# A change to a kernel

A Trainium2 kernel in Tile. Each change is traced through the code before it is run; then its result is given, and at the end why.

## The inputs

From the reference program:

~~~python
D_MODEL = 1024
BATCH = 1
SEQ = 2048
DEPTH = 1
DEC_BATCH = 8
DEC_SEQ = 8
PAST_LEN = 4096
PAGE_SIZE = 128
HEAD_DIM = 64
D_ATTN = D_MODEL // 2
D_RWKV = D_MODEL - D_ATTN
N_HEADS = D_ATTN // HEAD_DIM
N_KV_HEADS = 2
GQA_GROUP = N_HEADS // N_KV_HEADS
D_KV = N_KV_HEADS * HEAD_DIM
WINDOW = 128
BLOCK = 128
ROPE_THETA = 10000.0
RWKV_HEADS = D_RWKV // HEAD_DIM
D_DECAY_LORA = 32
D_A_LORA = 32
D_GATE_LORA = 96
D_SHIFT = 3 * D_RWKV + D_DECAY_LORA + D_A_LORA + D_GATE_LORA
D_IN = D_ATTN + 2 * D_KV + D_SHIFT
D_FF = 2816
CONV_W = 3
RMS_EPS = 1e-6
GN_EPS = 64e-5
NEG_INF = -1e30
kernel_name = "hymba_swa_sink_rwkv7_convffn_step"
_drawn_inputs = setup_inputs
def setup_inputs(seed: int = 0) -> dict:
    key = jax.random.key(seed)
    ks = jax.random.split(key, 32)
    nrm = lambda i, shape, s: jax.random.normal(ks[i], shape, jnp.float32) * s
    unif = lambda i, shape, lo, hi: jax.random.uniform(ks[i], shape, jnp.float32, lo, hi)
    L = DEPTH
    return {
        "x_prompt": nrm(0, (BATCH, SEQ, D_MODEL), 1.0),
        "x_sample": nrm(1, (DEC_BATCH, DEC_SEQ, D_MODEL), 1.0),
        "cache_k_win": nrm(2, (L, DEC_BATCH, WINDOW, N_KV_HEADS, HEAD_DIM), 1.0),
        "cache_v_win": nrm(3, (L, DEC_BATCH, WINDOW, N_KV_HEADS, HEAD_DIM), 1.0),
        "state_shift": nrm(4, (L, DEC_BATCH, D_SHIFT), 1.0),
        "state_wkv": nrm(5, (L, DEC_BATCH, RWKV_HEADS, HEAD_DIM, HEAD_DIM), 0.3),
        "state_conv": nrm(6, (L, DEC_BATCH, CONV_W - 1, D_FF), 1.0),
        "g_pre_mix": 1.0 + nrm(7, (L, D_MODEL), 0.05),
        "w_in": nrm(8, (L, D_MODEL, D_IN), D_MODEL ** -0.5),
        "attn_sinks": nrm(9, (L, N_HEADS), 0.5),
        "mu_shift": unif(10, (L, D_SHIFT), 0.0, 1.0),
        "w0": unif(11, (L, D_RWKV), -1.5, 1.5),
        "w_decay_up": nrm(12, (L, D_DECAY_LORA, D_RWKV), 0.1),
        "a0": nrm(13, (L, D_RWKV), 0.1),
        "w_a_up": nrm(14, (L, D_A_LORA, D_RWKV), 0.1),
        "w_g_up": nrm(15, (L, D_GATE_LORA, D_RWKV), D_GATE_LORA ** -0.5),
        "k_k": 0.85 + nrm(16, (L, D_RWKV), 0.05),
        "k_a": 1.0 + nrm(17, (L, D_RWKV), 0.05),
        "r_k": nrm(18, (L, RWKV_HEADS, HEAD_DIM), 0.1),
        "gn_w": 1.0 + nrm(19, (L, D_RWKV), 0.05),
        "gn_b": nrm(20, (L, D_RWKV), 0.01),
        "w_out": nrm(21, (L, D_MODEL, D_MODEL), D_MODEL ** -0.5),
        "g_post_mix": 1.0 + nrm(22, (L, D_MODEL), 0.05),
        "g_pre_ffn": 1.0 + nrm(23, (L, D_MODEL), 0.05),
        "w_ffn_in": nrm(24, (L, D_MODEL, 2 * D_FF), D_MODEL ** -0.5),
        "conv_w": nrm(25, (L, CONV_W, D_FF), CONV_W ** -0.5),
        "conv_b": nrm(26, (L, D_FF), 0.01),
        "w_ffn_out": nrm(27, (L, D_FF, D_MODEL), D_FF ** -0.5),
        "g_post_ffn": 1.0 + nrm(28, (L, D_MODEL), 0.05),
    }
def setup_inputs(seed=0):
    import zlib
    import numpy as np
    out = dict(_drawn_inputs(seed))
    spreads = {}
    factors = {'attn_sinks': 8.0, 'k_k': 4.585, 'gn_b': 7.68, 'conv_b': 8.0}
    for name, (base, spread) in spreads.items():
        noise = np.random.default_rng([zlib.crc32(name.encode()), seed]).standard_normal(out[name].shape)
        drawn = base * np.exp(spread * noise) if base else spread * noise
        out[name] = __import__('jax').numpy.asarray(drawn.astype(out[name].dtype))
    for name, factor in factors.items():
        out[name] = (out[name] * factor).astype(out[name].dtype)
    return out
~~~

## The kernel

This version passes the check below. Parts that the changes do not touch are left out, as marked.

~~~python
import math
from contextlib import ExitStack
import numpy as np
import concourse.bass as bass
import concourse.tile as tile
from concourse import mybir
F32 = mybir.dt.float32
F32R = mybir.dt.float32r
I32 = mybir.dt.int32
AF = mybir.ActivationFunctionType
ALU = mybir.AluOpType
AX = mybir.AxisListType
PSUM = bass.MemoryType.PSUM
DRAM = bass.MemoryType.DRAM
D = 1024
KT = 8
HD = 64
NH = 8
WIN = 128
DB = 8
DS = 8
NS = DB * DS
FF = 2816
NF = FF // 128
DSH = 1696
RMS_EPS = 1e-6
GN_EPS = 64e-5
T = 256
CH = 64
NC_ = T // CH
TW = T + NS
NB = T // 128
CDEC = math.exp(-0.5)
NEG = -1e30
UW, GT, GW = 288, 512, 512 + NS
XB, WB, WA, WC, XT = 11, 3, 2, 5, 6
V_MU, V_W0, V_A0, V_KK, V_KA, V_RK, V_GW, V_GB, V_GPRE = 0, 14, 18, 22, 26, 30, 34, 38, 42
NV = 50
def newton(v, out, src, scale, eps, tmp):
    x, t = tmp
    v.tensor_scalar(out=x, in0=src, scalar1=scale, scalar2=eps, op0=ALU.mult, op1=ALU.add)
    v.tensor_scalar(out=out.bitcast(I32), in0=x.bitcast(I32), scalar1=1, scalar2=None, op0=ALU.arith_shift_right)
    v.tensor_scalar(out=out.bitcast(I32), in0=out.bitcast(I32), scalar1=-1.0, scalar2=float(0x5F3759DF), op0=ALU.mult, op1=ALU.add)
    for _ in range(3):
        v.tensor_tensor(out=t, in0=out, in1=out, op=ALU.mult)
        v.scalar_tensor_tensor(out=t, in0=t, scalar=-0.5, in1=x, op0=ALU.mult, op1=ALU.mult)
        v.scalar_tensor_tensor(out=out, in0=t, scalar=1.5, in1=out, op0=ALU.add, op1=ALU.mult)
def rsqrt(nc, pool, out, src, scale, eps, n, p, tag="nr"):
    newton(nc.vector, out, src, scale, eps, [pool.tile([128, 8], F32, tag=tag, name=f"nr{i}", bufs=2)[:p, :n] for i in range(2)])
def groups(seq):
    return [(t0, min(GT, seq - t0) + (NS if t0 + GT >= seq else 0), t0 + GT >= seq) for t0 in range(0, seq, GT)]
def units(n):
    m = (n + UW - 1) // UW
    return [(i * (n // m), n // m) for i in range(m)]
class Seg:
    BUFS = {"k": 4}
    SHARED = {"v", "bv", "e", "arbk"}
    def __init__(self, c0, n, nb, nl, cl, sfx, scanm, prev, nxt):
        self.c0, self.n, self.nb, self.nl, self.cl, self.sfx = c0, n, nb, nl, cl, sfx
        self.scanm, self.prev, self.next = scanm, prev, nxt
class TagPools:
    def __init__(self, pools):
        self.pools = pools
    def tile(self, shape, dt, tag, **kw):
        return self.pools[tag].tile(shape, dt, tag=tag, **kw)
class Pools:
    EARLY = {"k", "r", "e1", "h", "ls0", "ls1", "cosT", "sinT", "dg", "rb", "e"}
    MID = {"q", "kx", "vt", "s", "pT", "sm"}
    def __init__(self, *pools):
        self.pools = pools
    def tile(self, shape, dt, tag, **kw):
        late, mid, early = self.pools
        return (early if tag in self.EARLY else mid if tag in self.MID else late).tile(shape, dt, tag=tag, **kw)
class Mixer:
    def __init__(self, tc, nc, a, seq, oT, pools):
        self.tc, self.nc, self.a, self.seq, self.oT = tc, nc, a, seq, oT
        self.cp, self.sp, self.pp, self.dp = pools
        self.mp = self.sp
        self.gps = ExitStack()
        self.gp = self.gps.enter_context(tc.tile_pool(name="gp", bufs=2))
        self.banks = {}
        self.k_prev = None
        self.v_prev = None
        self.consts()
    def t2(self, name, w=512, p=128, dt=F32, tag="t2", bufs=None):
        t = self.sp.tile([128, w], dt, tag=tag, name=name, **({"bufs": bufs} if bufs else {}))
        return t if p == 128 else t[:p]
    def b4(self, shape, name, tag):
        return self.sp.tile(shape, F32, tag=tag, name=name, bufs={"G": 4, "s": 2, "Gs": 1, "st": 4}[tag])
    def ps(self, name, tag="wk"):
        tag = self.banks.get(tag, tag)
        return self.pp.tile([128, 512], F32, tag=tag, name=name, bufs={"gm": 2, "in": 1, "at": 2, "wk": 2, "py": 1}[tag])
    def mixed(self, t0, n):
        g = min(t0 // GT, len(self.oT) - 1)
        return self.oT[g][:, :, t0 - GT * g:t0 - GT * g + n]
    def rsqrt(self, out, src, scale, eps, n, p=128, tag="nr"):
        rsqrt(self.nc, self.sp, out, src, scale, eps, n, p, tag)
    def consts(self):
        nc, cp, a = self.nc, self.cp, self.a
        for n, shape in (("vec", [128, NV]), ("ident", [128, 128]), ("ones", [128, 128])):
            t = cp.tile(shape, F32, name=n)
# ... lines 102 to 105 left out
        self.omu = cp.tile([128, 14], F32, name="omu")
        v.tensor_scalar(out=self.omu, in0=vec[:, V_MU:V_MU + 14], scalar1=-1.0, scalar2=1.0, op0=ALU.mult, op1=ALU.add)
        self.hw0 = cp.tile([128, 4], F32, name="hw0")
        v.tensor_scalar(out=self.hw0, in0=vec[:, V_W0:V_W0 + 4], scalar1=0.5, scalar2=None, op0=ALU.mult)
        self.ha0 = cp.tile([128, 4], F32, name="ha0")
        v.tensor_scalar(out=self.ha0, in0=vec[:, V_A0:V_A0 + 4], scalar1=0.5, scalar2=None, op0=ALU.mult)
        self.hkk = cp.tile([128, 4], F32, name="hkk")
        v.tensor_scalar(out=self.hkk, in0=vec[:, V_KK:V_KK + 4], scalar1=0.5, scalar2=None, op0=ALU.mult)
        self.hka = cp.tile([128, 4], F32, name="hka")
        v.tensor_scalar(out=self.hka, in0=vec[:, V_KA:V_KA + 4], scalar1=0.5, scalar2=None, op0=ALU.mult)
        self.oka = cp.tile([128, 4], F32, name="oka")
        v.tensor_scalar(out=self.oka, in0=vec[:, V_KA:V_KA + 4], scalar1=-0.5, scalar2=1.0, op0=ALU.mult, op1=ALU.add)
        self.scanm = cp.tile([128, TW], F32, name="scanm")
# ... lines 119 to 121 left out
        self.carry = cp.tile([128, 14, 1], F32, name="carry")
        nc.gpsimd.memset(self.carry, 0.0)
        self.nshift = cp.tile([128, 14, 8], F32, name="nshift")
        nc.gpsimd.memset(self.nshift, 0.0)
        self.S = []
        for i in range(2):
            s = cp.tile([128, 4, 128], F32, name=f"S{i}")
# ... lines 129 to 131 left out
    def more_consts(self):
        nc, cp, a = self.nc, self.cp, self.a
        for n, shape in (("sel", [128, 32]), ("blockones", [128, 128]),
                         ("wkmask", [128, 128]), ("amask", [128, 256]), ("sink", [128, 8]), ("g_up", [96, 512]),
                         ("smask", [128, 128]), ("samask", [128, 160]), ("ssink", [128, 2]), ("sshift", [128, 14, 8])):
            t = cp.tile(shape, F32, name=n)
            nc.sync.dma_start(out=t, in_=a[n])
            setattr(self, n, t)
    def stacks(self):
        nc, cp, a = self.nc, self.cp, self.a
# ... lines 142 to 146 left out
        for j in range(2):
            w = cp.tile([96, 512], F32R, name=f"lw{j}")
# ... lines 149 to 155 left out
        self.sel2 = cp.tile([40, 512], F32R, name="sel2")
        self.d2 = cp.tile([40, TW], F32R, name="d2")
# ... lines 158 to 161 left out
    def stack(self, t, s, j):
        nc = self.nc
        x = self.sp.tile([96, s.n], F32R, tag=f"ls{j}" + s.sfx, name="ls", bufs=1)
        q, o = slice(32 * j, 32 * j + 32), slice(32 - 32 * j, 64 - 32 * j)
        nc.scalar.copy(out=x[q], in_=t[q])
        nc.vector.tensor_copy(out=x[64:96], in_=t[q])
        nc.vector.tensor_tensor(out=x[o], in0=t[q], in1=x[q].bitcast(F32), op=ALU.subtract)
        return x
    def vcol(self, base, i, p=128):
        return self.vec[:p, base + i:base + i + 1]
    def prep_x(self, t0, n, c0):
        nc, sp, a = self.nc, self.sp, self.a
        xhi, xlo = self.xhi, self.xlo
        nt = (n + 127) // 128
        ss = sp.tile([128, 4], F32, tag="ss", name="ss", bufs=2)
# ... lines 177 to 183 left out
        rs = sp.tile([128, 4], F32, tag="rs", name="rs", bufs=2)
        self.rsqrt(rs[:w, :nt], ss[:w, :nt], 1.0 / D, RMS_EPS, nt, w)
        pb = self.ps("rb_ps", "in")
        for i in range(nt):
            dg = sp.tile([128, 128], F32, tag="dg", name="dg", bufs=1)
            nc.vector.tensor_scalar(out=dg[:w, :w], in0=self.ident[:w, :w], scalar1=rs[:w, i:i + 1], scalar2=None, op0=ALU.mult)
            nc.tensor.matmul(pb[:, i * 128:i * 128 + w], self.ones[:w, :], dg[:w, :w], start=True, stop=True)
        rb = self.t2("rb", w=T, tag="rb", bufs=1)
# ... lines 192 to 199 left out
    def gemm(self, src, m):
# ... lines 201 to 204 left out
        for k0 in (0, KT // 2):
            w = gp.tile([128, KT // 2, 128], F32, tag="w", name="w", bufs=6)
            nc.sync.dma_start(out=w[:, :, :m], in_=src[:, k0:k0 + KT // 2, :])
            wh = gp.tile([128, KT // 2, 128], F32R, tag="wh", name="wh", bufs=6)
            nc.scalar.copy(out=wh[:, :, :m], in_=w[:, :, :m])
            wl = gp.tile([128, KT // 2, 128], F32R, tag="wl", name="wl", bufs=6)
            nc.gpsimd.tensor_tensor(out=wl[:, :, :m], in0=w[:, :, :m], in1=wh[:, :, :m].bitcast(F32), op=ALU.subtract)
            halves.append((k0, wh, wl))
        ps = self.ps("gm", "gm")
# ... lines 214 to 221 left out
    def f(self, s, tag, name, bufs):
        own = s.sfx and tag not in Seg.SHARED
        return self.sp.tile([128, s.n], F32, tag=tag + s.sfx if own else tag, name=name + s.sfx, bufs=Seg.BUFS.get(tag, 1) if own else bufs)
    def shift(self, i, pss, tag, bufs):
        nc, sp = self.nc, self.sp
        outs = []
        m = pss[0].shape[0]
        for s, ps in zip(self.segs, pss):
            r3 = lambda t: t.rearrange("p (b l) -> p b l", l=s.nl)
            out = self.f(s, tag, tag, bufs)
            h = sp.tile([128, s.nb, s.nl + 1], F32, tag="h" + s.sfx, name="h", bufs=2)[:m]
# ... lines 233 to 241 left out
    def rwkv_inputs(self):
# ... lines 243 to 249 left out
        for s, t in zip(segs, sg):
# ... lines 251 to 253 left out
            s.EC = self.sp.tile([128, s.n // s.cl, 4], F32, tag="ec" + s.sfx, name="ec", bufs=2)
# ... lines 255 to 263 left out
        for s, ps in zip(segs, pss):
# ... lines 265 to 275 left out
    def pair_inputs(self, s, p, k, r, vt):
        nc, sp, v = self.nc, self.sp, self.nc.vector
# ... lines 278 to 281 left out
        pw, pa = pwa[:, 0:n], pwa[:, 256:256 + n]
# ... lines 283 to 289 left out
        e1 = sp.tile([128, n // s.cl, s.cl + 1], F32, tag="e1" + s.sfx, name="e1", bufs=2)
# ... lines 291 to 294 left out
        ar = sp.tile([128, n // 64, 128], F32, tag="arbk", name="ar", bufs=16)
        bk = sp.tile([128, n // 64, 128], F32, tag="arbk", name="bk", bufs=16)
# ... lines 297 to 315 left out
    def scores(self, G, ars, bks, mask):
        nc = self.nc
        pe, po = self.ps("sc_e"), self.ps("sc_o")
        for p in range(4):
            nc.tensor.matmul(pe[:, 128 * p:128 * p + 128], bks[p][0:64], ars[p][0:64], start=True, stop=True)
            nc.tensor.matmul(po[:, 128 * p:128 * p + 128], bks[p][64:128], ars[p][64:128], start=True, stop=True)
        m = mask.unsqueeze(1).to_broadcast([128, 4, 128])
        Gv = G.rearrange("p (q e) t -> p e q t", e=2)
        for i, ps in enumerate((pe, po)):
            nc.vector.tensor_tensor(out=Gv[:, i], in0=ps.rearrange("p (q t) -> p q t", t=128), in1=m, op=ALU.mult)
        return G
    def invert(self, Gs):
        nc, sp, v = self.nc, self.sp, self.nc.vector
        n = len(Gs)
        nb = n * 16
        dg = self.dp.tile([128, 1024], F32, tag="dg", name="dgr")
# ... lines 332 to 337 left out
        gb = sp.tile([128, 32, 32], F32, tag="iv", name="gb", bufs=2)
        nc.sync.dma_start(out=gb[:nb], in_=dg[:nb, :].rearrange("q (s t) -> q s t", t=32))
        tt = sp.tile([128, 32, 32], F32, tag="iv", name="tt", bufs=2)
        tmp = sp.tile([128, 256], F32, tag="ivt", name="tmp", bufs=1)
# ... lines 342 to 352 left out
        dx = self.dp.tile([128, 1024], F32, tag="dx", name="dxr")
        nc.sync.dma_start(out=dx[:nb, :], in_=xx[:nb].rearrange("q s t -> q (s t)"))
        dt = self.dp.tile([128, 1024], F32, tag="dt", name="dtr")
        nc.scalar.dma_start(out=dt[:nb, :], in_=tt[:nb].rearrange("q s t -> q (s t)"))
        for c, G in enumerate(Gs):
# ... lines 358 to 361 left out
            zt = sp.tile([64, 256], F32, tag="zt", name="zt", bufs=2)
            t11 = zt[0:32].rearrange("s (h t) -> s h t", t=32)
            nc.scalar.dma_start(out=t11, in_=dt[16 * c:16 * c + 8, :].rearrange("h (s t) -> s h t", t=32))
            pz = self.ps("pz", "wk")
# ... lines 366 to 373 left out
    def bk_tok(self, bks, name):
        nc = self.nc
        ps = self.ps("bkt")
        for p in range(4):
            nc.tensor.transpose(ps[:, 128 * p:128 * p + 128], bks[p], self.ident)
        t = self.t2(name, tag="bkt", bufs=2)
        nc.scalar.copy(out=t, in_=ps)
        return t
    def solve(self, G, uv, state):
# ... lines 383 to 396 left out
        nc.scalar.activation(out=uv[0:64], in_=pu[0:64], func=AF.Copy, scale=-1.0)
    def outputs(self, py, G, uv, state):
        nc = self.nc
        hq = [slice(64 * h, 64 * h + 64) for h in range(NH)]
        for p in range(4):
            for i, (l, r) in enumerate(state(p)):
                nc.tensor.matmul(py[:, 128 * p:128 * p + 128], l, r, start=p == 0 and i == 0, stop=False)
        for h in range(NH):
            nc.tensor.matmul(py[:, hq[h]], G[:, h, 64:128], uv[:, hq[h]], start=False, stop=h == NH - 1)
    def chain(self, s, Gs):
        nc, sp, v = self.nc, self.sp, self.nc.vector
        AR, BK, V, EC = s.AR, s.BK, s.V, s.EC
        hh = [slice(0, 64), slice(64, 128)]
# ... lines 410 to 413 left out
        for c in range(NC_):
# ... lines 415 to 428 left out
            se = sp.tile([128, 4, 64], F32, tag="se", name="se", bufs=1)
# ... lines 430 to 440 left out
                py = self.ps("py", "py")
# ... lines 442 to 445 left out
    def groupnorm(self, y, w=128):
        nc, sp, v = self.nc, self.sp, self.nc.vector
        y3 = y[:w].rearrange("q (h d) -> q h d", d=HD)
        st = sp.tile([128, 8], F32, tag="st", name="st", bufs=4)[:w]
# ... lines 450 to 452 left out
        sq = self.t2("sq", tag="rhs", bufs=2)[:w]
        nc.scalar.activation(out=sq, in_=y[:w], func=AF.Square)
        var = sp.tile([128, 8], F32, tag="st", name="var", bufs=4)[:w]
        v.tensor_reduce(out=var, in_=sq.rearrange("q (h d) -> q h d", d=HD), op=ALU.add, axis=AX.X)
        rs = sp.tile([128, 8], F32, tag="st", name="rsg", bufs=4)[:w]
        self.rsqrt(rs, var, 1.0 / HD, GN_EPS, 8, w, "nrg")
        v.tensor_tensor(out=y3, in0=y3, in1=rs.unsqueeze(2).to_broadcast([w, 8, HD]), op=ALU.mult)
    def finish(self, ys, s, t0):
        nc, v = self.nc, self.nc.vector
        n, BV, sg = s.n, s.BV, s.sg
        for p in range(0, 4, 2):
            pt, pg = self.ps("pt", "wk"), self.ps("pg", "wk")
            o = self.t2("fin", tag="rhs", bufs=2)
            o3, pt3, pg3 = [t.rearrange("q (j t) -> q j t", t=256)[:, :, 0:n] for t in (o, pt, pg)]
            for j in range(2):
                nc.tensor.matmul(pg3[:, j], self.g_up[:, 128 * (p + j):128 * (p + j) + 128], sg[0:96], start=True, stop=True)
            for j in range(2):
                for i, y in enumerate(ys):
                    w = min(128, n - 128 * i)
                    nc.tensor.transpose(pt3[:, j, 128 * i:128 * i + w], y[:w, 128 * (p + j):128 * (p + j) + 128], self.ident[:w, :w])
            for j in range(2):
                nc.scalar.activation(out=o3[:, j], in_=pt3[:, j], func=AF.Identity, scale=self.vcol(V_GW, p + j), bias=self.vcol(V_GB, p + j))
                nc.gpsimd.tensor_tensor(out=o3[:, j], in0=o3[:, j], in1=BV[p + j], op=ALU.add)
            v.tensor_tensor(out=o3, in0=o3, in1=pg3, op=ALU.mult)
            nc.sync.dma_start(out=self.mixed(t0, n)[4 + p:6 + p].rearrange("j q t -> q j t"), in_=o3)
    def qkv(self, g):
        nc, sp, a, v = self.nc, self.sp, self.a, self.nc.vector
        segs = self.segs
        for s in segs:
# ... lines 482 to 485 left out
            s.q = sp.tile([128, 4, s.n], F32, tag="q" + s.sfx, name="q", bufs=1)
# ... lines 487 to 498 left out
        for s, ps in zip(segs, self.gemm(a["w_all"][17], 128)):
# ... lines 500 to 502 left out
            s.vts = sp.tile([w, s.n // w, 128], F32, tag="vt" + s.sfx, name="vts", bufs=1 if s.sfx else 2)
# ... lines 504 to 507 left out
    def softmax(self, s, w, sink, nh, kw):
        nc, sp, v = self.nc, self.sp, self.nc.vector
        small = lambda n: sp.tile([128, 8], F32, tag="sm", name=n, bufs=10)[:w, :nh]
# ... lines 511 to 523 left out
        nc, sp, v = self.nc, self.sp, self.nc.vector
# ... lines 525 to 577 left out
    def sample_attend(self, sg):
        nc, sp, a, v = self.nc, self.sp, self.a, self.nc.vector
# ... lines 580 to 583 left out
        qs = sp.tile([128, DB, 4, DS], F32, tag="bkt", name="qs", bufs=2)
# ... lines 585 to 587 left out
        for hb in range(2):
            s = sp.tile([128, 2, 192], F32, tag="rhs", name="ssc", bufs=2)
# ... lines 590 to 619 left out
    def sample_rwkv(self, s):
        nc, sp, a, v = self.nc, self.sp, self.a, self.nc.vector
        hh = [slice(0, 64), slice(64, 128)]
        SAR, SBK, V, SEC = [t[:, 0, :] for t in s.AR], [t[:, 0, :] for t in s.BK], s.V, s.EC
        G = s.G
# ... lines 625 to 639 left out
        def masked(x):
            def state(p):
                am = sp.tile([128, DB, 64], F32, tag="rhs", name="am", bufs=2)
                nc.gpsimd.tensor_tensor(out=am, in0=SAR[p][:, x:x + 64].unsqueeze(1).to_broadcast([128, DB, 64]), in1=bm, op=ALU.mult)
                return [(am[:, b, :], sts[p][:, b, :]) for b in range(DB)]
            return state
        self.solve(G, uv, masked(0))
        py = self.ps("spy", "py")
# ... lines 648 to 650 left out
        rm = sp.tile([128, DB], F32, tag="rm", name="rm", bufs=1)
        nc.scalar.dma_start(out=rm, in_=a["rowm2"])
        for p in range(4):
# ... lines 654 to 657 left out
            sn = sp.tile([128, DB, 64], F32, tag="rhs", name="sn", bufs=2)
# ... lines 659 to 669 left out
    def sample_place(self, on):
        self.sp, self.banks = (self.tp, {"wk": "gm", "py": "in", "at": "gm"}) if on else (self.mp, {})
    def sample_scores(self, sm):
        self.tp = self.gps.enter_context(self.tc.tile_pool(name="tp", bufs=1, reuse_waits="tile", side="right"))
        self.sample_place(True)
        sm.G = self.b4([128, NH, 128], "Gs", "Gs")
        self.scores(sm.G, [t[:, 0, :] for t in sm.AR], [t[:, 0, :] for t in sm.BK], self.smask)
        self.sample_place(False)
    def sample(self, sm):
        nc, a = self.nc, self.a
        self.sample_place(True)
        self.sample_rwkv(sm)
        self.sample_attend(sm)
        pk = self.ps("pks", "at")
        nc.tensor.transpose(pk[:NS, 0:128], sm.kx, self.ident)
        ks = self.sp.tile([NS, 128], F32, tag="bm", name="ks", bufs=1)
# ... lines 686 to 690 left out
        nc.scalar.dma_start(out=a["o_shift_s"], in_=self.nshift)
        self.sample_place(False)
    def start(self, g, sample):
        gp = self.gp
        pr = Seg(0, T, 1, T, CH, "", self.scanm[:, 0:T], self.carry, self.carry)
        sm = Seg(T, NS, DB, DS, DS, "_s", self.scanm[:, T:TW], self.sshift if sample else None, self.nshift)
        self.segs = [pr, sm] if sample else [pr]
        self.xhi = gp.tile([128, KT, TW], F32R, tag="xhi", name="xhi", bufs=1)
        self.xlo = gp.tile([128, KT, TW], F32R, tag="xlo", name="xlo", bufs=1)
        self.prep_x(T * g, T, 0)
        if sample:
            self.prep_x(self.seq, NS, T)
    def group(self, g, sample, last, nxt):
# ... lines 704 to 707 left out
        if nxt:
            self.start(*nxt)
        else:
            self.gps.close()
        if sample:
            self.sample_scores(sm)
        Gs = [self.scores(self.b4([128, NH, 128], "G", "G"), [t[:, c, :] for t in pr.AR], [t[:, c, :] for t in pr.BK], self.wkmask)
              for c in range(NC_)]
        self.invert(Gs + [sm.G] if sample else Gs)
        self.attend(g, pr)
        if sample:
# ... lines 719 to 729 left out
def y_rows(y, c):
    return y[64 * (c % 2):64 * (c % 2) + 64]
def mix_phase(tc, nc, a, seq, oT):
    with tc.tile_pool(name="cp", bufs=1) as cp, tc.tile_pool(name="sp", bufs=2) as sp, tc.tile_pool(name="mp", bufs=2) as mp, \
            tc.tile_pool(name="ep", bufs=2) as ep, tc.tile_pool(name="pp", bufs=2, space=PSUM) as pp, \
            tc.tile_pool(name="dp", bufs=2, space=DRAM) as dp:
        m = Mixer(tc, nc, a, seq, oT, (cp, Pools(sp, mp, ep), pp, dp))
        ng = seq // T
        smp = [g == ng - 1 for g in range(ng)]
        m.start(0, smp[0])
        m.more_consts()
        m.stacks()
        for g in range(ng):
            m.group(g, smp[g], g == ng - 1, (g + 1, smp[g + 1]) if g + 1 < ng else None)
        m.gps.close()
class FFN:
    def __init__(self, tc, nc, a, seq, oT, x2, xn, pools):
        self.tc, self.nc, self.a, self.seq, self.oT, self.x2, self.xn = tc, nc, a, seq, oT, x2, xn
        self.cp, self.sp, self.pp = pools
        self.turn = 1
        cp = self.cp
        self.ones = cp.tile([128, 128], F32, name="fones")
        nc.scalar.dma_start(out=self.ones, in_=a["ones"])
        self.gT = cp.tile([128, 3 * KT], F32, name="gT")
        nc.scalar.dma_start(out=self.gT, in_=a["gT"])
        self.cw = cp.tile([128, NF, 4], F32, name="cw")
        nc.scalar.dma_start(out=self.cw, in_=a["cw"])
        self.sconv = cp.tile([128, NF, DB, 2], F32, name="sconv")
        nc.scalar.dma_start(out=self.sconv, in_=a["sconv"])
        self.nconv = cp.tile([128, NF, DB, 2], F32, name="nconv")
        self.zcar = cp.tile([128, NF, 2], F32, name="zcar")
        nc.gpsimd.memset(self.zcar, 0.0)
    def ps(self, name, tag, bufs):
        return self.pp.tile([128, 512], F32, tag=tag, name=name, bufs=bufs)
    def t(self, tag, bufs, w, dt=F32, width=UW):
        return self.sp.tile([128, width], dt, tag=tag, name=tag, bufs=bufs)[:, :w]
    def weights(self, src):
        nc = self.nc
        w = self.t("w", WB, D, F32, D)
        nc.sync.dma_start(out=w, in_=src)
        i = self.turn = 1 - self.turn
        wh, wl = [self.t(x + "ab"[i], (WA, WC)[i], D, F32R, D) for x in ("wh", "wl")]
        self.parts(wh, wl, w, nc.gpsimd)
        return wh, wl
    def parts(self, hi, lo, src, eng):
        self.nc.scalar.copy(out=hi, in_=src)
        eng.tensor_tensor(out=lo, in0=src, in1=hi.bitcast(F32), op=ALU.subtract)
    def square(self, acc, x, first):
        nc = self.nc
        if first:
            nc.scalar.activation(out=acc, in_=x, func=AF.Square)
        else:
            sq = self.t("sq", 2, x.shape[1])
            nc.scalar.activation(out=sq, in_=x, func=AF.Square)
            nc.gpsimd.tensor_tensor(out=acc, in0=acc, in1=sq, op=ALU.add)
    def rms(self, acc, w):
        v = self.nc.vector
        ps = self.ps("ms", "o", 4)[:, :w]
        self.nc.tensor.matmul(ps, self.ones, acc, start=True, stop=True)
        r = self.t("rb", 2, w)
        newton(v, r, ps, 1.0 / D, RMS_EPS, [self.t("nr", 2, w) for _ in range(2)])
        return r
    def mixed(self, t0, o, w, tag=("mx", KT, UW)):
        oT = self.oT[t0 // GT]
        t0 += o
        nc, a, v = self.nc, self.a, self.nc.vector
        hi, lo, m, st = [], [], [], {}
        def load():
            for k in range(KT):
                r = self.t("r", 3, w)
                nc.sync.dma_start(out=r, in_=oT[k, :, o:o + w])
                hi.append(self.t("oh", KT, w, F32R)), lo.append(self.t("ol", KT, w, F32R))
                self.parts(hi[k], lo[k], r, v)
        def product(c):
            wh, wl = self.weights(a["w_out"][c])
            ps = self.ps("mx", "o", 4)[:, :w]
            for i, (u, x) in enumerate(((wh, hi), (wh, lo), (wl, hi))):
                for k in range(KT):
                    nc.tensor.matmul(ps, u[:, 128 * k:128 * k + 128], x[k], start=i == 0 and k == 0, stop=i == 2 and k == KT - 1)
            m.append(self.t(tag[0], tag[1], w, F32, tag[2]))
            nc.scalar.copy(out=m[c], in_=ps)
            if c == 0:
                st["s"] = self.t("sa", 3, w)
            self.square(st["s"], m[c], c == 0)
        def norm():
            st["r"] = self.rms(st["s"], w)
        def residual(c0):
            if c0 == 0:
                st["s"] = self.t("sa", 3, w)
            for c in range(c0, c0 + KT // 2):
                x = self.t("xt", XT, w)
                nc.sync.dma_start(out=x, in_=a["xT"][:, c, t0:t0 + w])
                v.scalar_tensor_tensor(out=m[c], in0=m[c], scalar=self.gT[:, c:c + 1], in1=st["r"], op0=ALU.mult, op1=ALU.mult)
                v.tensor_tensor(out=m[c], in0=m[c], in1=x, op=ALU.add)
                nc.scalar.dma_start(out=self.x2[c, :, t0:t0 + w], in_=m[c])
                self.square(st["s"], m[c], c == 0)
        def store(c0):
            for c in range(c0, c0 + KT // 2):
                x = self.t("xt", XT, w)
                v.scalar_tensor_tensor(out=x, in0=m[c], scalar=self.gT[:, KT + c:KT + c + 1], in1=st["r"], op0=ALU.mult, op1=ALU.mult)
                nc.scalar.dma_start(out=self.xn[c, :, t0:t0 + w], in_=x)
        at = lambda f, c: lambda: f(c)
        two = lambda c: [product(c + i) for i in range(2)]
        rest = lambda: None
        return [load] + [at(two, c) for c in range(0, KT, 2)] + [rest, norm, at(residual, 0), at(residual, KT // 2), rest, norm,
                                                                 at(store, 0), at(store, KT // 2)]
    def load(self, t0, n, sample):
        nc, v = self.nc, self.nc.vector
        np_ = n - (NS if sample else 0)
        nblk = (n + 511) // 512
        blks = [(i * (n // nblk), n // nblk) for i in range(nblk)]
        xhi, xlo = [], []
        for k in range(KT):
            hi, lo = [self.t(x, XB, n, F32R, GW) for x in ("xhi", "xlo")]
            for o, w in units(n):
                r = self.t("r", 3, w)
                nc.sync.dma_start(out=r, in_=self.xn[k, :, t0 + o:t0 + o + w])
                self.parts(hi[:, o:o + w], lo[:, o:o + w], r, v)
            xhi.append(hi), xlo.append(lo)
        return t0, n, np_, blks, xhi, xlo, sample
    def project(self, grp, accs, fc, hid, w2):
        nc, v = self.nc, self.nc.vector
        for o, w in grp[3]:
            for c in range(KT):
                q = slice(128 * c, 128 * c + 128)
                ps = self.ps("pf", "o", 4)[:, :w]
                for j in range(2):
                    (hh, hl), (wh, wl) = hid[j], w2[j]
                    nc.tensor.matmul(ps, wh[:, q], hh[:, o:o + w], start=j == 0, stop=False)
                    nc.tensor.matmul(ps, wh[:, q], hl[:, o:o + w], start=False, stop=False)
                    nc.tensor.matmul(ps, wl[:, q], hh[:, o:o + w], start=False, stop=j == 1)
                acc = accs[c][:, o:o + w]
                if fc == 0:
                    v.tensor_copy(out=acc, in_=ps)
                else:
                    v.tensor_tensor(out=acc, in0=acc, in1=ps, op=ALU.add)
            if fc == NF - 2:
                self.steps[0:0] = self.close(accs, grp[0], o, w, grp[-1])
                while grp[-1] and self.steps:
                    self.step()
    def close(self, accs, t0, o, w, last):
        nc, a, v = self.nc, self.a, self.nc.vector
        us = [slice(o + p, o + p + m) for p, m in units(w)]
        tag, bufs = ("ol", KT) if last else ("r", 3)
        todo = [(c, u) for c in range(KT) for u in us]
        xs, rs = [], []
        def load():
            c, u = todo[len(xs)]
            xs.append(self.t(tag, bufs, u.stop - u.start))
            nc.sync.dma_start(out=xs[-1], in_=self.x2[c, :, t0 + u.start:t0 + u.stop])
        if last:
            for _ in todo:
                load()
        ss = [self.t("sa", 3, u.stop - u.start) for u in us]
        for u, s in zip(us, ss):
            for c in range(KT):
                self.square(s, accs[c][:, u], c == 0)
        def norm():
            rs.extend(self.rms(s, s.shape[1]) for s in ss)
        def residual():
            for j, (c, u) in enumerate(todo):
                while len(xs) < min(j + bufs, len(todo)):
                    load()
                y = self.t("xt", XT, u.stop - u.start)
                v.scalar_tensor_tensor(out=y, in0=accs[c][:, u], scalar=self.gT[:, 2 * KT + c:2 * KT + c + 1], in1=rs[us.index(u)],
                                       op0=ALU.mult, op1=ALU.mult)
                (v if last and j % 2 == 0 else nc.gpsimd).tensor_tensor(out=y, in0=y, in1=xs[j], op=ALU.add)
                nc.scalar.dma_start(out=a["y"][c, :, t0 + u.start:t0 + u.stop], in_=y)
        return [norm, residual]
    def run(self, groups):
        a = self.a
        self.steps = []
        todo = None
        steps = lambda t0, n, _: [s for o, w in units(n) for s in self.mixed(t0, o, w)]
        t0, n, _ = groups[0]
        first = [s for i, (o, w) in enumerate(units(n)) for s in self.mixed(t0, o, w, ("acc", KT, GW) if i else ("mx", KT, UW))]
        m = len(first) // 2
        for i in range(m + 5):
            for j in (i, m + i - 5):
                if i < m if j == i else j >= m:
                    first[j]()
        nxt = self.load(*groups[0])
        for gi in range(len(groups)):
            grp = nxt
            t0, n, np_, blks, xhi, xlo, sample = grp
            self.steps += steps(*groups[gi + 1]) if gi + 1 < len(groups) else []
            accs = None
            for fc in range(0, NF, 2):
                hid = []
                for f in range(fc, fc + 2):
                    hid.append(self.hidden(f, xhi, xlo, n, np_, blks, sample))
                    self.step()
                w2 = [self.weights(a["w2"][f]) for f in range(fc, fc + 2)]
                if todo:
                    self.project(*todo)
                    if fc:
                        self.step()
                if accs is None:
                    accs = [self.t("acc", KT, n, F32, GW) for _ in range(KT)]
                todo = (grp, accs, fc, hid, w2)
            if gi + 1 < len(groups):
                nxt = self.load(*groups[gi + 1])
        self.project(*todo)
    def step(self):
        if self.steps:
            self.steps.pop(0)()
    def hidden(self, f, xhi, xlo, n, np_, blks, sample):
        nc, sp, a, v = self.nc, self.sp, self.a, self.nc.vector
        pss = []
        for g in range(2):
            wh, wl = self.weights(a["w1"][f, g])
            out = []
            for o, w in blks:
                ps = self.ps("pz", "z", 4)
                for k in range(KT):
                    c = slice(128 * k, 128 * k + 128)
                    nc.tensor.matmul(ps[:, :w], wh[:, c], xhi[k][:, o:o + w], start=k == 0, stop=False)
                    nc.tensor.matmul(ps[:, :w], wh[:, c], xlo[k][:, o:o + w], start=False, stop=False)
                    nc.tensor.matmul(ps[:, :w], wl[:, c], xhi[k][:, o:o + w], start=False, stop=k == KT - 1)
                out.append(ps)
            pss.append(out)
        cw = lambda j: self.cw[:, f, j:j + 1]
        z = sp.tile([128, 580], F32, tag="zz", name="zz", bufs=2)
        c = sp.tile([128, GW], F32, tag="c", name="c", bufs=2)
        nc.gpsimd.tensor_copy(out=z[:, 0:2], in_=self.zcar[:, f, :])
        zs = None
        if sample:
            zs = sp.tile([128, DB, DS + 2], F32, tag="zs", name="zs", bufs=2)
            nc.gpsimd.tensor_copy(out=zs[:, :, 0:2], in_=self.sconv[:, f])
        for ps, (o, w) in zip(pss[0], blks):
            m = min(w, np_ - o)
            nc.scalar.copy(out=z[:, 2 + o:2 + o + m], in_=ps[:, :m])
            if m < w:
                nc.scalar.copy(out=zs[:, :, 2:], in_=ps[:, m:w].rearrange("p (b l) -> p b l", l=DS))
            nc.scalar.activation(out=c[:, o:o + w], in_=ps[:, :w], func=AF.Identity, scale=cw(2), bias=cw(3))
        for j in range(2):
            v.scalar_tensor_tensor(out=c[:, :np_], in0=z[:, j:j + np_], scalar=cw(j), in1=c[:, :np_], op0=ALU.mult, op1=ALU.add)
            if sample:
                cs = c[:, np_:n].rearrange("p (b l) -> p b l", l=DS)
                v.scalar_tensor_tensor(out=cs, in0=zs[:, :, j:j + DS], scalar=cw(j), in1=cs, op0=ALU.mult, op1=ALU.add)
        nc.gpsimd.tensor_copy(out=self.zcar[:, f, :], in_=z[:, np_:np_ + 2])
        if sample:
            nc.gpsimd.tensor_copy(out=self.nconv[:, f], in_=zs[:, :, DS:DS + 2])
        nc.scalar.activation(out=c[:, :n], in_=c[:, :n], func=AF.Silu)
        for ps, (o, w) in zip(pss[1], blks):
            v.tensor_tensor(out=c[:, o:o + w], in0=c[:, o:o + w], in1=ps[:, :w], op=ALU.mult)
        hh = sp.tile([128, GW], F32R, tag="hh", name="hh", bufs=4)
        hl = sp.tile([128, GW], F32R, tag="hl", name="hl", bufs=4)
        nc.scalar.copy(out=hh[:, :n], in_=c[:, :n])
        nc.gpsimd.tensor_tensor(out=hl[:, :n], in0=c[:, :n], in1=hh[:, :n].bitcast(F32), op=ALU.subtract)
        return hh, hl
    def finish(self):
        self.nc.scalar.dma_start(out=self.a["o_conv"], in_=self.zcar)
        self.nc.scalar.dma_start(out=self.a["o_conv_s"], in_=self.nconv)
def ffn_phase(tc, nc, a, seq, oT, x2, xn):
    with ExitStack() as st:
        pool = lambda name, **kw: st.enter_context(tc.tile_pool(name=name, bufs=1, reuse_waits="tile", **kw))
        cp, pp = pool("cp2"), pool("pp2", space=PSUM)
        tags = [["xhi", "xlo", "hh", "hl", "zz", "c", "whb", "wlb", "zs", "rb", "nr"], ["mx", "sa", "sq"], ["r", "oh", "ol", "w", "wha", "wla"],
                ["xt", "acc"]]
        m = FFN(tc, nc, a, seq, oT, x2, xn, (cp, TagPools({t: p for i, ts in enumerate(tags) for p in [pool(f"f{i}")] for t in ts}), pp))
        m.run(groups(seq))
        m.finish()
def layout(inp):
    f = lambda x: np.ascontiguousarray(x, dtype=np.float32)
    o = {}
    xp, xs = np.asarray(inp["x_prompt"])[0], np.asarray(inp["x_sample"]).reshape(NS, D)
    seq = xp.shape[0]
    x = np.concatenate([xp, xs], 0)
    n = x.shape[0]
    o["x"] = f(x)
    o["xT"] = f(x.T.reshape(KT, 128, n).transpose(1, 0, 2))
    w = np.asarray(inp["w_in"])[0]
    kt = lambda c: c.reshape(KT, 128, -1).transpose(1, 0, 2)
    rw = w[:, 768:]
    tiles = [rw[:, 512 + 128 * p:640 + 128 * p] for p in range(4)]
    tiles += [rw[:, 128 * p:128 * p + 128] for p in range(4)]
    tiles += [rw[:, 1024 + 128 * p:1152 + 128 * p] for p in range(4)]
    hq = lambda h: w[:, 64 * h:64 * h + 64]
    tiles += [np.concatenate([hq(g), hq(g + 4)], 1) for g in range(4)]
    tiles += [w[:, 512:640], w[:, 640:768]]
    o["w_all"] = f(np.stack([kt(t) for t in tiles]))
    o["w_l"] = f(kt(rw[:, 1536:]))
    def shift_tiles(v):
        v = np.asarray(v, np.float32).reshape(-1, DSH)
        out = np.zeros((14, 128, v.shape[0]), np.float32)
        for p in range(4):
            out[p] = v[:, 512 + 128 * p:640 + 128 * p].T
            out[4 + p] = v[:, 128 * p:128 * p + 128].T
            out[8 + p] = v[:, 1024 + 128 * p:1152 + 128 * p].T
        out[12, :64] = v[:, 1536:1600].T
        out[13, :96] = v[:, 1600:].T
        return out
    vec = np.zeros((128, NV), np.float32)
    vec[:, V_MU:V_MU + 14] = shift_tiles(inp["mu_shift"])[:, :, 0].T
    for b, k in ((V_W0, "w0"), (V_A0, "a0"), (V_KK, "k_k"), (V_KA, "k_a"), (V_RK, "r_k"), (V_GW, "gn_w"), (V_GB, "gn_b")):
        vec[:, b:b + 4] = np.asarray(inp[k]).reshape(4, 128).T
    vec[:, V_GPRE:V_GPRE + 8] = np.asarray(inp["g_pre_mix"]).reshape(8, 128).T
    o["vec"] = vec
    o["sshift"] = f(shift_tiles(inp["state_shift"]).transpose(1, 0, 2))
    sink = np.asarray(inp["attn_sinks"]).reshape(NH)
    o["sink"] = f(np.broadcast_to(sink, (128, NH)))
    o["ssink"] = f(np.tile(np.repeat(sink.reshape(2, 4).T, DS, axis=0), (4, 1)))
    o["lora_up"] = f(np.concatenate([np.asarray(inp["w_decay_up"])[0], np.asarray(inp["w_a_up"])[0]], 0))
    o["g_up"] = f(np.asarray(inp["w_g_up"])[0])
    o["ckT"] = f(np.asarray(inp["cache_k_win"])[0].transpose(2, 3, 0, 1).reshape(128, DB, WIN))
    o["ck"] = f(np.asarray(inp["cache_k_win"])[0].reshape(DB, WIN, 128))
    o["cv"] = f(np.asarray(inp["cache_v_win"])[0].reshape(DB, WIN, 128))
    s0 = np.asarray(inp["state_wkv"])[0].reshape(DB, 4, 2, HD, HD)
    o["s0T"] = f(s0.transpose(1, 2, 4, 0, 3).reshape(4, 128, DB, HD))
    wo = np.asarray(inp["w_out"])[0]
    heads = [wo[64 * h:64 * h + 64] for h in range(NH)]
    rows = np.concatenate([np.concatenate([heads[g], heads[g + 4]], 0) for g in range(4)] + [wo[512:]], 0)
    o["w_out"] = f(rows.reshape(KT, 128, KT, 128).transpose(2, 1, 0, 3).reshape(KT, 128, D))
    w1 = np.asarray(inp["w_ffn_in"])[0]
    o["w1"] = f(w1.reshape(KT, 128, 2, NF, 128).transpose(3, 2, 1, 0, 4).reshape(NF, 2, 128, D))
    o["w2"] = f(np.asarray(inp["w_ffn_out"])[0].reshape(NF, 128, D))
    cw = np.concatenate([np.asarray(inp["conv_w"])[0], np.asarray(inp["conv_b"])], 0)
    o["cw"] = f(cw.reshape(4, NF, 128).transpose(2, 1, 0))
    o["sconv"] = f(np.asarray(inp["state_conv"])[0].reshape(DB, 2, NF, 128).transpose(3, 2, 0, 1))
    o["gT"] = f(np.stack([np.asarray(inp[k])[0] for k in ("g_post_mix", "g_pre_ffn", "g_post_ffn")]).reshape(3 * KT, 128).T)
    o.update(constants(seq))
    return o, seq
def constants(seq):
# ... lines 1054 to 1071 left out
    sa = np.zeros((128, 160), np.float32)
# ... lines 1073 to 1083 left out
    pos = np.concatenate([np.arange(seq), np.tile(4096 + np.arange(DS), DB)]).astype(np.float32)
    ang = inv[:, None] * pos[None]
    cos, sin = np.cos(ang), np.sin(ang)
    o["cosT"] = np.ascontiguousarray(np.tile(cos, (4, 1)), dtype=np.float32)
    o["sinT"] = np.ascontiguousarray(np.concatenate([-sin, sin, -sin, sin], 0), dtype=np.float32)
    return o
def out_shapes(seq):
    return {"y": (KT, 128, seq + NS), "o_k": (128, 128), "o_v": (128, 128), "o_shift": (128, 14), "o_wkv": (128, 4, 64),
            "o_conv": (128, NF, 2), "o_k_s": (DB, WIN, 128), "o_v_s": (DB, WIN, 128), "o_shift_s": (128, 14, DB),
            "o_wkv_s": (4, 128, DB, HD), "o_conv_s": (128, NF, DB, 2)}
# ... lines 1094 to 1096 left out
    def unshift(t):
        t = t.transpose(1, 0, 2)
        rows = [t[4 + p] for p in range(4)] + [t[p] for p in range(4)] + [t[8 + p] for p in range(4)] + [t[12, :64], t[13, :96]]
        return np.concatenate(rows, 0).T
# ... lines 1101 to 1114 left out
def program(tc, nc, a, seq):
    with tc.tile_pool(name="xd", bufs=1, space=DRAM) as xd:
        gs = groups(seq)
        oT = [xd.tile([KT, 128, n], F32, name=f"oT{i}") for i, (_, n, _) in enumerate(gs)]
        x2 = xd.tile([KT, 128, seq + NS], F32, name="x2d")
        xn = xd.tile([KT, 128, seq + NS], F32, name="xnd")
        mix_phase(tc, nc, a, seq, oT)
        ffn_phase(tc, nc, a, seq, oT, x2, xn)
def kernel(**inputs):
    import concourse.bacc as bacc
    from concourse.bass_utils import run_bass_kernel_spmd
    arrays, seq = layout(inputs)
    nc = bacc.Bacc("TRN2", target_bir_lowering=False, num_devices=1, dynamic_dma_scratch_size=1024)
    a = {n: nc.dram_tensor("in_" + n, x.shape, mybir.dt.from_np(x.dtype), kind="ExternalInput").ap() for n, x in arrays.items()}
    for n, shape in out_shapes(seq).items():
        a[n] = nc.dram_tensor("out_" + n, shape, F32, kind="ExternalOutput").ap()
    with tile.TileContext(nc) as tc:
        program(tc, nc, a, seq)
    r = run_bass_kernel_spmd(nc, [{"in_" + n: x for n, x in arrays.items()}], core_ids=[0]).results[0]
    return assemble({n: r["out_" + n] for n in out_shapes(seq)}, inputs, seq)
~~~

## The check

Each version is built for the chip and then run in the instruction-level simulator with its race detector on. The run must end, and the outputs must be finite and agree with the reference within bounds. A version can fail by a data race, a semaphore race, a deadlock, NaN or inf, wrong values, a read of memory that it has not written, or a refusal by the build. The simulator fills memory that was never written with NaN and refuses most reads of bytes that still belong to an earlier tile. Tile gives a tile its slot at its first write; tiles of one tag take their slots in the order in which the code first writes them, while other ready work may be reordered; a deadlock over slots is found when the kernel is built.

## Change 1, to the kernel above

~~~diff
--- before.py
+++ after.py
@@ -74,7 +74,7 @@
 class Mixer:
     def __init__(self, tc, nc, a, seq, oT, pools):
         self.tc, self.nc, self.a, self.seq, self.oT = tc, nc, a, seq, oT
-        self.cp, self.sp, self.pp, self.dp = pools
+        self.cp, self.sp, self.pp, self.pa, self.dp = pools
         self.mp = self.sp
         self.gps = ExitStack()
         self.gp = self.gps.enter_context(tc.tile_pool(name="gp", bufs=2))
@@ -89,7 +89,8 @@
         return self.sp.tile(shape, F32, tag=tag, name=name, bufs={"G": 4, "s": 2, "Gs": 1, "st": 4}[tag])
     def ps(self, name, tag="wk"):
         tag = self.banks.get(tag, tag)
-        return self.pp.tile([128, 512], F32, tag=tag, name=name, bufs={"gm": 2, "in": 1, "at": 2, "wk": 2, "py": 1}[tag])
+        pool = self.pa if tag == "at" else self.pp
+        return pool.tile([128, 512], F32, tag=tag, name=name, bufs={"gm": 2, "in": 1, "at": 2, "wk": 2, "py": 1}[tag])
     def mixed(self, t0, n):
         g = min(t0 // GT, len(self.oT) - 1)
         return self.oT[g][:, :, t0 - GT * g:t0 - GT * g + n]
@@ -732,8 +733,9 @@
 def mix_phase(tc, nc, a, seq, oT):
     with tc.tile_pool(name="cp", bufs=1) as cp, tc.tile_pool(name="sp", bufs=2) as sp, tc.tile_pool(name="mp", bufs=2) as mp, \
             tc.tile_pool(name="ep", bufs=2) as ep, tc.tile_pool(name="pp", bufs=2, space=PSUM) as pp, \
+            tc.tile_pool(name="pa", bufs=2, space=PSUM) as pa, \
             tc.tile_pool(name="dp", bufs=2, space=DRAM) as dp:
-        m = Mixer(tc, nc, a, seq, oT, (cp, Pools(sp, mp, ep), pp, dp))
+        m = Mixer(tc, nc, a, seq, oT, (cp, Pools(sp, mp, ep), pp, pa, dp))
         ng = seq // T
         smp = [g == ng - 1 for g in range(ng)]
         m.start(0, smp[0])
@@ -745,8 +747,8 @@
 class FFN:
     def __init__(self, tc, nc, a, seq, oT, x2, xn, pools):
         self.tc, self.nc, self.a, self.seq, self.oT, self.x2, self.xn = tc, nc, a, seq, oT, x2, xn
-        self.cp, self.sp, self.pp = pools
-        self.turn = 1
+        self.cp, self.sp, self.pp, self.pa = pools
+        self.turn, self.bank, self.early = 0, False, True
         cp = self.cp
         self.ones = cp.tile([128, 128], F32, name="fones")
         nc.scalar.dma_start(out=self.ones, in_=a["ones"])
@@ -759,15 +761,20 @@
         self.nconv = cp.tile([128, NF, DB, 2], F32, name="nconv")
         self.zcar = cp.tile([128, NF, 2], F32, name="zcar")
         nc.gpsimd.memset(self.zcar, 0.0)
-    def ps(self, name, tag, bufs):
-        return self.pp.tile([128, 512], F32, tag=tag, name=name, bufs=bufs)
+    def ps(self, name, z=False):
+        if z:
+            return self.pp.tile([128, 512], F32, tag="z", name=name, bufs=4)
+        self.bank = not self.bank
+        pool, tag = (self.pa, "oa") if self.early or self.bank else (self.pp, "ob")
+        return pool.tile([128, 512], F32, tag=tag, name=name, bufs=2)
     def t(self, tag, bufs, w, dt=F32, width=UW):
         return self.sp.tile([128, width], dt, tag=tag, name=tag, bufs=bufs)[:, :w]
     def weights(self, src):
         nc = self.nc
         w = self.t("w", WB, D, F32, D)
         nc.sync.dma_start(out=w, in_=src)
-        i = self.turn = 1 - self.turn
+        self.turn += 1
+        i = not self.early and self.turn % (WA + WC) >= WA
         wh, wl = [self.t(x + "ab"[i], (WA, WC)[i], D, F32R, D) for x in ("wh", "wl")]
         self.parts(wh, wl, w, nc.gpsimd)
         return wh, wl
@@ -784,7 +791,7 @@
             nc.gpsimd.tensor_tensor(out=acc, in0=acc, in1=sq, op=ALU.add)
     def rms(self, acc, w):
         v = self.nc.vector
-        ps = self.ps("ms", "o", 4)[:, :w]
+        ps = self.ps("ms")[:, :w]
         self.nc.tensor.matmul(ps, self.ones, acc, start=True, stop=True)
         r = self.t("rb", 2, w)
         newton(v, r, ps, 1.0 / D, RMS_EPS, [self.t("nr", 2, w) for _ in range(2)])
@@ -802,7 +809,7 @@
                 self.parts(hi[k], lo[k], r, v)
         def product(c):
             wh, wl = self.weights(a["w_out"][c])
-            ps = self.ps("mx", "o", 4)[:, :w]
+            ps = self.ps("mx")[:, :w]
             for i, (u, x) in enumerate(((wh, hi), (wh, lo), (wl, hi))):
                 for k in range(KT):
                     nc.tensor.matmul(ps, u[:, 128 * k:128 * k + 128], x[k], start=i == 0 and k == 0, stop=i == 2 and k == KT - 1)
@@ -852,7 +859,7 @@
         for o, w in grp[3]:
             for c in range(KT):
                 q = slice(128 * c, 128 * c + 128)
-                ps = self.ps("pf", "o", 4)[:, :w]
+                ps = self.ps("pf")[:, :w]
                 for j in range(2):
                     (hh, hl), (wh, wl) = hid[j], w2[j]
                     nc.tensor.matmul(ps, wh[:, q], hh[:, o:o + w], start=j == 0, stop=False)
@@ -908,6 +915,7 @@
             for j in (i, m + i - 5):
                 if i < m if j == i else j >= m:
                     first[j]()
+        self.early = False
         nxt = self.load(*groups[0])
         for gi in range(len(groups)):
             grp = nxt
@@ -940,7 +948,7 @@
             wh, wl = self.weights(a["w1"][f, g])
             out = []
             for o, w in blks:
-                ps = self.ps("pz", "z", 4)
+                ps = self.ps("pz", True)
                 for k in range(KT):
                     c = slice(128 * k, 128 * k + 128)
                     nc.tensor.matmul(ps[:, :w], wh[:, c], xhi[k][:, o:o + w], start=k == 0, stop=False)
@@ -984,10 +992,10 @@
 def ffn_phase(tc, nc, a, seq, oT, x2, xn):
     with ExitStack() as st:
         pool = lambda name, **kw: st.enter_context(tc.tile_pool(name=name, bufs=1, reuse_waits="tile", **kw))
-        cp, pp = pool("cp2"), pool("pp2", space=PSUM)
-        tags = [["xhi", "xlo", "hh", "hl", "zz", "c", "whb", "wlb", "zs", "rb", "nr"], ["mx", "sa", "sq"], ["r", "oh", "ol", "w", "wha", "wla"],
-                ["xt", "acc"]]
-        m = FFN(tc, nc, a, seq, oT, x2, xn, (cp, TagPools({t: p for i, ts in enumerate(tags) for p in [pool(f"f{i}")] for t in ts}), pp))
+        cp, pp, pa = pool("cp2"), pool("pp2", space=PSUM), pool("pa2", space=PSUM)
+        tags = [["xhi", "xlo", "hh", "hl", "zz", "c", "whb", "wlb", "zs"], ["mx", "sa", "sq"], ["r", "oh", "ol", "w", "wha", "wla"],
+                ["rb", "nr", "xt", "acc"]]
+        m = FFN(tc, nc, a, seq, oT, x2, xn, (cp, TagPools({t: p for i, ts in enumerate(tags) for p in [pool(f"f{i}")] for t in ts}), pp, pa))
         m.run(groups(seq))
         m.finish()
 def layout(inp):
~~~

### Trace

1. Hunks in order.
- `Mixer.__init__`: unpacks a fifth pool, `self.pa`.
- `Mixer.ps`: tag "at" (2 slots) comes from `pa`; "gm", "in", "wk", "py" stay in `pp`.
- `mix_phase`: opens PSUM pool `pa` and passes `(cp, Pools(...), pp, pa, dp)`.
- `FFN.__init__`: fourth pool `pa`; `turn, bank, early = 0, False, True`.
- `FFN.ps`: tag "o" (4 slots) becomes "oa" (2, in `pa2`) and "ob" (2, in `pp2`); "z" keeps 4.
- `weights`: the choice of "wha"/"wla" (`WA` = 2) or "whb"/"wlb" (`WC` = 5) changes from alternation to `turn % 7 >= 2`, always "a" while `early`.
- `rms`, `product`, `project`, `hidden`: new `ps` signature.
- `run`: `self.early = False` before `self.load(*groups[0])`.
- `ffn_phase`: PSUM pool `pa2`; tags "rb", "nr" move from `f0` to `f3`.

2. PSUM space. A `[128, 512]` F32 tile is 2 KiB per partition, one bank; the Trainium skill, page "PSUM — Partial Sum Buffer", gives 8 banks. Mixer: `pp` holds gm 2 + in 1 + wk 2 + py 1 = 6, `pa` holds 2, total 8. FFN: `pp2` holds z 4 + ob 2 = 6, `pa2` holds 2, total 8. Both equal the totals before. The tuple orders match their unpacking. Under `sample_place(True)` the line `tag = self.banks.get(tag, tag)` maps "at" to "gm" before the pool test, so those tiles come from `pp`. The other users of "at" are partly left out.

3. SBUF space and names. The tags and counts are unchanged: "wha", "wla" 2 slots, "whb", "wlb" 5 slots. "rb" and "nr" (2 × 288 × 4 = 2304 bytes each) change pool only, and every tag is still in `tags`. In `"ab"[i]` and `(WA, WC)[i]`, `i` is now a bool, which indexes as 0 or 1.

4. "oa"/"ob" lifetimes. In `product`, the tile is written by 24 matmuls, the first with `start=i == 0 and k == 0`, then read by `nc.scalar.copy(out=m[c], in_=ps)`. In `project`, six matmuls beginning with `start=j == 0`, then one `v.tensor_copy` or `v.tensor_tensor`. In `rms`, one matmul, and `src` is read only by the first line of `newton`. Does any such tile outlive two later tiles of its tag? Each last read is traced before the next `self.ps` call, so a single slot would be enough. Each tile is its own bank and each group opens with a start flag, so no accumulation group shares a bank.

5. The early phase. `groups(2048)` gives n = 512, 512, 512, 576; `units(512)` gives two units of 256. `first` holds 2 × 13 steps with 16 `product` calls, each taking one "wha"/"wla" pair out of 2 slots. The pair is read only by that product's matmuls, traced before the next `weights`. The writes of weight j+2 need the matmuls of product j, which need `hi`/`lo` from `load` and an "oa" slot freed by the copy of an earlier product; all are traced earlier. `turn` is 16 when `early` goes false.

6. Weight lifetimes in the main loop. One `fc` trip calls `weights` as f0g0, f0g1, step, f1g0, f1g1, step, w2a, w2b, then `project(*todo)` of the trip before, then a step. A `hidden` weight dies inside `hidden`. A w2 pair lives through the whole next trip, up to its `project`. A step that is `two` adds two calls. A tile needs the tile `bufs` places before it in its tag to be released.

With alternation, w2a and w2b fall on different tags: in "a" the old w2 holds one slot, short tiles use the other, and the new w2 takes that other slot before `project`. With the new rule "a" is taken at `turn % 7` in {0, 1}, two in a row.

7. Group 0 by hand. `self.steps` holds, per unit: load, two ×4, rest, norm, residual ×2, rest, norm, store ×2. `weights` increments first, so the first turn is 17.
- Trip fc=0: f0: 17, 18 (b, b). Step: load. f1: 19, 20 (b, b). Step: two, 21, 22 (a, a). w2: 23, 24 (b, b; residues 2, 3). `todo` is None.
- Trip fc=2: 23 and 24 are live in "b". f0: 25, 26 (b, b). Step two: 27 (b), 28 (a). f1: 29 (a), 30 (b). Step two: 31, 32 (b, b). w2: 33, 34 (b, b). Then `project` reads 23, 24. Live "b" at the peak: 23, 24, 33, 34, four of five. Short "b" tiles before that use three free slots. With slots from a free pool this closes; with strict rotation, 30 would be five places after 23 in "b" (23, 24, 25, 26, 27, 30) and would block. In the passing code a "a" w2 is followed by several "a" tiles before its `project` with 2 slots, so allocation is from free slots. Step after `project`: two, 35, 36 (a, a).
- Trip fc=4: live 33, 34 (b). f0: 37, 38. Step: rest. f1: 39, 40. Step: norm. w2: 41 (residue 6, b), 42 (residue 0, a). `project` frees 33, 34. Step: residual.
- Trip fc=6: live 41 (b), 42 (a). f0: 43 (a, the free slot), 44. Step: residual. f1: 45, 46. Step: rest. w2: 47, 48 (b, b). `project` frees 41, 42. Step: norm.
- Trip fc=8: live 47, 48. f0: 49, 50 (a, a). Step: store. f1: 51, 52. Step: store. w2: 53, 54 (b, b); peak four "b". Step: load of unit 2.
- Trip fc=10: live 53, 54. f0: 55 (b), 56 (a). Step two: 57 (a), 58. f1: 59, 60. Step two: 61, 62. w2: 63, 64, residues 0 and 1, both "a". Both slots of "wha"/"wla" are now held until the `project` of trip fc=12. Step after `project`: two, 65, 66 (b, b).
- Trip fc=12: f0: 67, 68 (b, b). Step: the fourth two, 69 (residue 6, b) and 70 (residue 0, a).

8. Can turn 70 get a slot? It is the weight of `product(7)` of unit 2, written by `self.nc.scalar.copy(out=hi, in_=src)` into "wha". Both slots belong to 63 and 64, whose readers are the matmuls in `project`, traced later in trip fc=12. Other ready work may be reordered, so can that `project` run first? It reads `hid` and `w2` of trip fc=10, already written, but writes "oa"/"ob" tiles. After `early`, `self.bank = not self.bank` alternates tags: `product(7)` takes one tag, and `project` takes both in turn over its eight `c` tiles. Tiles of one tag are first written in code order, so the `project` tiles in the tag of `product(7)` come after its first matmul, which reads the weight of turn 70. Tiles 63 and 64 are read at every `c` (`wh[:, q]`), so their release needs those blocked tiles. The cycle is closed: 70 → release of 63/64 → `project` PSUM tile → `product(7)` PSUM tile → 70.

9. Remaining places. Turn 71 (f1g0, also "a") is blocked the same way. The moved pools change addresses, and with them the waits for users of released pools on those bytes, and no read moves ahead of its write.

10. Weighing. Space, names and PSUM groups close. The slot cycle of step 8 follows from trace order alone, holds on every schedule, and is found when the kernel is built, before any run. The forecast is a deadlock over the "wha"/"wla" slots in group 0, trip fc=12.

Verdict before the run: it deadlocks (chance of passing: 4 in 100).

### Result

The version deadlocked.

~~~text
DeadlockException: Deadlock detected!
Tile zs_28521 (needed by I-28522, InstTensorCopy from kernel.py::966) is waiting for a slot of tag 'zs' (without tag= or offset=, a tile's tag is its name) of pool 'f0' (bufs=2); all of that tag's slots are held by zs_28121, zs_28256.
Tile xt_19741 (needed by I-19742, InstDMACopy from kernel.py::828) is waiting for a slot of tag 'xt' (without tag= or offset=, a tile's tag is its name) of pool 'f3' (bufs=6); all of that tag's slots are held by xt_19619, xt_19625, xt_19633, xt_19641, xt_19725, xt_19733.
Tile wha_19339 (needed by I-19341, InstTensorCopy from kernel.py::782) is waiting for a slot of tag 'wha' (without tag= or offset=, a tile's tag is its name) of pool 'f2' (bufs=2); all of that tag's slots are held by wha_19079, wha_19085.
Tile zz_19711 (needed by I-19713, InstTensorCopy from kernel.py::962) is waiting for a slot of tag 'zz' (without tag= or offset=, a tile's tag is its name) of pool 'f0' (bufs=2); all of that tag's slots are held by zz_19435, zz_19604.
Tile w_19680 (needed by I-19681, InstDMACopy from kernel.py::775) is waiting for a slot of tag 'w' (without tag= or offset=, a tile's tag is its name) of pool 'f2' (bufs=3); all of that tag's slots are held by w_19337, w_19373, w_19649.
If the tiles on a line above must be live at the same time, raise bufs= for their tag or give some of them another tag.
  line 1139, in kernel: with tile.TileContext(nc) as tc:
~~~

## Trying a fix

Step 8 found this fault. The message shows wha_19339 waiting while both slots of 'wha' are held by wha_19079 and wha_19085, which fit turns 70, 63 and 64. A repair must keep the held w2 pair out of the two-slot tags; the five-slot tags have room for two pairs.

~~~diff
--- before.py
+++ after.py
@@ -770,10 +770,10 @@
     def t(self, tag, bufs, w, dt=F32, width=UW):
         return self.sp.tile([128, width], dt, tag=tag, name=tag, bufs=bufs)[:, :w]
-    def weights(self, src):
+    def weights(self, src, held=False):
         nc = self.nc
         w = self.t("w", WB, D, F32, D)
         nc.sync.dma_start(out=w, in_=src)
         self.turn += 1
-        i = not self.early and self.turn % (WA + WC) >= WA
+        i = not self.early and (held or self.turn % (WA + WC) >= WA)
         wh, wl = [self.t(x + "ab"[i], (WA, WC)[i], D, F32R, D) for x in ("wh", "wl")]
         self.parts(wh, wl, w, nc.gpsimd)
@@ -928,5 +928,5 @@
                     hid.append(self.hidden(f, xhi, xlo, n, np_, blks, sample))
                     self.step()
-                w2 = [self.weights(a["w2"][f]) for f in range(fc, fc + 2)]
+                w2 = [self.weights(a["w2"][f], True) for f in range(fc, fc + 2)]
                 if todo:
                     self.project(*todo)
~~~

In trace order every "a" weight now dies before the next call of weights. In "b" the old and new w2 pairs hold at most four of five slots, and a short weight beside the old pair makes three. Each slot is thus freed by work traced earlier, so no cycle remains over these tags. Slot counts and space are unchanged. The remaining risk is a second fault that the deadlock hid, perhaps in the moved pools or left-out lines. Chance of passing: 90 in 100.

The patched version passed the check.

The run confirms that keeping the `w2` pair in "b" clears the deadlock; the patched version was not run on a chip. The patch cures the fault. It gives up the 2-to-5 spread for the `w2` weights. "A repair must keep the held w2 pair out of the two-slot tags" is false: one of the pair may take an "a" slot, as in the passing kernel. No run tested the moved pools or the "oa"/"ob" split alone.

## Why change 1 failed

The deciding rule is the check's: tiles of one tag are first written in code order, so `project` cannot overtake `product(7)` in their shared PSUM tag. The message does not name this link; it comes from the code. The long `w2` lifetime also stands in the passing kernel, where `1 - self.turn` put the pair on different tags and left one "a" slot free for short-lived weights.

On a chip. The build stops while the instructions are being ordered, so no program exists and nothing reaches a chip.

The trace in hindsight. The forecast was right, and the deciding steps 7 and 8 hold. One sentence of step 6 is false: a tile does not need "the tile `bufs` places before it in its tag to be released", since any free slot of the tag serves, as step 7 goes on to argue. Step 7 inferred this from the passing code, and the result agrees: the printed wait is on 'wha', and no 'whb' wait at turn 30 is printed. The 'w' holders `w_19337, w_19373, w_19649` likely fit turns 70, 71 and 77, all "a", in line with step 9. Step 2 left the other users of "at" to left-out lines; the patched version keeps those hunks and passed.

To carry over. When a change alters how calls are spread over pool tags, run the counter by hand and check whether tiles whose readers are deferred to a later trip can fill every slot of a small tag. Then check whether another request for that tag is traced before those readers, and whether the readers must wait for it or for work that depends on it, as here through a second tag that they share.
